# A change to a kernel

A Trainium2 kernel in raw Bass. Each change is traced through the code before it is run; then its result is given, and at the end why.

## The inputs

From the reference program:

~~~python
D_MODEL = 1024
BATCH = 1
SEQ = 512
DEPTH = 1
GRID_W = 64
CTX_LEN = 256
N_MIXERS = 4
EPS = 1e-6
N_MOD = 6
FNET_GROUPS = 4
FNET_GROUP_DIM = D_MODEL // FNET_GROUPS
NA_HEADS = 16
NA_HEAD_DIM = D_MODEL // NA_HEADS
NA_WIN_ROWS = 8
NA_WIN_COLS = 16
SG_CHUNK = 128
SG_GROUPS = 4
SG_DIM = D_MODEL
SG_GROUP_DIM = SG_DIM // SG_GROUPS
ATT_HEADS = 16
ATT_KV_HEADS = 4
ATT_GROUP = ATT_HEADS // ATT_KV_HEADS
ATT_HEAD_DIM = D_MODEL // ATT_HEADS
ATT_Q_BLOCK = 128
ROPE_THETA = 10000.0
FFN_DIM = 2816
FFN_CONV = 3
CONV_WIDTH = D_MODEL
CONV_K = 3
RET_HEADS = 4
RET_QK_DIM = D_MODEL // RET_HEADS
RET_V_DIM = 2 * RET_QK_DIM
RET_QK = RET_HEADS * RET_QK_DIM
RET_V = RET_HEADS * RET_V_DIM
CHUNK = 128
ROPE_BASE = 10000.0
D_FF = -(-8 * D_MODEL // (3 * 256)) * 256
IN_SIZES = (CONV_WIDTH, CONV_WIDTH, CONV_WIDTH, RET_QK, RET_QK, RET_V, RET_V, D_MODEL, D_MODEL)
N_IN = sum(IN_SIZES)
_drawn_inputs = setup_inputs
def setup_inputs(seed=0):
    out = dict(first_inputs(seed))
    for name, value in second_inputs(seed + 1).items():
        if name != "x":
            out[name + "_2"] = value
    return out
def setup_inputs(seed=0):
    import zlib
    import numpy as np
    out = dict(_drawn_inputs(seed))
    spreads = {}
    factors = {'b_mod': 3.503,
     'g_norm_mix': 8.0,
     'g_norm_ffn': 6.199,
     'b_ffn_conv': 21.598,
     'g_ret_2': 3.775}
    for name, (base, spread) in spreads.items():
        noise = np.random.default_rng([zlib.crc32(name.encode()), seed]).standard_normal(out[name].shape)
        drawn = base * np.exp(spread * noise) if base else spread * noise
        out[name] = jnp.asarray(drawn.astype(out[name].dtype))
    for name, factor in factors.items():
        out[name] = (out[name] * factor).astype(out[name].dtype)
    return out
~~~

## The kernel

This version passes the check below. Parts that the changes do not touch are left out, as marked.

~~~python
from contextlib import ExitStack
import numpy as np
import concourse.bass as bass
from concourse import mybir
P = 128
D = 1024
T = 512
KT = D // P
TT = T // P
FF = 2816
FT = FF // P
GROUP = 256
HEADS, QK, V = 4, 256, 512
QT, VT = QK // P, V // P
EPS = 1e-6
PANEL = 8 * P
RAW, SPLIT = 4, 2
MOD_STEPS = 2
# ... lines 19 to 24 stand in the diff
FNET = 0
UP = [FNET + KT, 0]
# ... lines 27 to 32 left out
ROUT = HEAD1 + (HEADS - 1) * HEADP
WO = ROUT + VT
# ... lines 35 to 40 stand in the diff
           ("w_ffn_conv", 3 * FT), ("b_ffn_conv", FT), ("g_mix_2", KT), ("w_conv_2", 3 * KT),
           ("g_ret_2", HEADS * VT), ("g_ffn_2", KT), ("g_final_2", KT)]
# ... lines 43 to 48 left out
S_XR, S_DFT, S_DFTD, S_U = 0, 8, 12, 14
S_CONV, S_RET, S_MERGE, S_Q, S_K, S_V, S_S = 0, 0, 4, 8, 10, 12, 16
def tables():
# ... lines 52 to 59 left out
    rope = np.stack([np.cos(ang), np.sin(ang)])
    relative = np.arange(REL)[None] - (TT - 1) * P - np.arange(P)[:, None]
    made = {"dft_tokens": dft_tokens, "dft_features": dft_features, "rope": rope, "relative": relative}
    return {n: np.ascontiguousarray(v.astype(np.float32)) for n, v in made.items()}
def build(nc, t, out):
    F32, F32R = mybir.dt.float32, mybir.dt.float32r
    ALU, ACT = mybir.AluOpType, mybir.ActivationFunctionType
    MUL, ADD, SUB = ALU.mult, ALU.add, ALU.subtract
    ds = bass.ds
    ctx = ExitStack()
    with ctx:
        def sb(name, shape, dt=F32):
            return ctx.enter_context(nc.sbuf_tensor(name, shape, dt))
        def sem(name):
            return ctx.enter_context(nc.semaphore(name))
        res = sb("res", [P, KT, T])
        act_hi, act_lo = sb("act_hi", [P, KT, T], F32R), sb("act_lo", [P, KT, T], F32R)
        wide_hi, wide_lo = sb("wide_hi", [P, FT, T], F32R), sb("wide_lo", [P, FT, T], F32R)
        gates = sb("gates", [P, 2 * KT, T])
        raw = sb("raw", [P, RAW, PANEL])
        w_hi, w_lo = sb("w_hi", [P, SPLIT, PANEL], F32R), sb("w_lo", [P, SPLIT, PANEL], F32R)
        tmp = sb("tmp", [P, 7, T])
        rope = sb("rope", [P, 2, T])
        decay = sb("decay", [P, REL])
        cols = sb("cols", [P, COLS - EARLY])
        lg = sb("lg", [P, 2 * HEADS])
        mod = sb("mod", [P, 6 * KT])
        gain_ffn, gain_12 = sb("gain_ffn", [P, KT]), sb("gain_12", [P, KT])
        small = sb("small", [P, 8, TT])
        eps, eps_squared, zero = sb("eps", [P, 1]), sb("eps_squared", [P, 1]), sb("zero", [P, 1])
        ones = sb("ones", [P, P])
        eps_ones = sb("eps_ones", [P, P])
        ps = ctx.enter_context(nc.psum_tensor("ps", [P, 8, T], F32))
# ... lines 93 to 102 left out
        def col(name, i=0):
            return cols[:, ds(i + AT[name] - EARLY, 1)]
# ... lines 105 to 110 left out
        def f32(ap):
            return ap.bitcast(F32)
# ... lines 113 to 125 left out
        def mod_acc(c):
            first = 2 if c in (1, 3) else 5
# ... lines 128 to 135 left out
        hi_made, split_done, panel_used = sem("hi_made"), sem("split_done"), sem("panel_used")
        consts_set = sem("consts_set")
        chain, act_chain = sem("chain"), sem("act_chain")
        silu_c_made, x_squared, x_std, x_rstd = sem("silu_c_made"), sem("x_squared"), sem("x_std"), sem("x_rstd")
        xr_hi_made, xr_made = sem("xr_hi_made"), sem("xr_made")
# ... lines 141 to 147 stand in the diff
        fnet_done, fnet_free = sem("fnet_done"), sem("fnet_free")
        res_squared, squares_added = sem("res_squared"), sem("squares_added")
        norm_summed, norm_std, norm_rstd = sem("norm_summed"), sem("norm_std"), sem("norm_rstd")
        normed, norm_hi_made = sem("normed"), sem("norm_hi_made")
        up_done, conv_step, silu_made, prod_made, prod_hi_made, wide_ready = (
# ... lines 153 to 161 stand in the diff
        v_done, v_summed, v_mean, v_hi_made, v_ready = (sem(n) for n in ("v_done", "v_summed", "v_mean", "v_hi_made", "v_ready"))
        s_done, s_decayed, s_hi_made, s_ready = (sem(n) for n in ("s_done", "s_decayed", "s_hi_made", "s_ready"))
# ... lines 164 to 174 stand in the diff
            def view(w, k):
                return w.rearrange("(k p) n -> p k n", k=k)
# ... lines 177 to 179 left out
            def panel(p, slot, src, blocks, first=False):
                if not first:
                    sp.wait_ge(split_done, p - RAW + 1)
                dst = raw[:, slot, :].rearrange("p (k n) -> p k n", k=blocks)
# ... lines 184 to 291 left out
            ret_out(HEADS - 1, ROUT, ROUT)
            w_o = view(t["w_o_2"], KT)
# ... lines 294 to 301 stand in the diff
        def _(pool):
            nc.gpsimd.memset(ones[:, :], 1.0).then_inc(consts_set, 1)
            nc.gpsimd.memset(zero[:, :], 0.0).then_inc(consts_set, 1)
            nc.gpsimd.memset(eps[:, :], EPS).then_inc(consts_set, 1)
            nc.gpsimd.memset(eps_squared[:, :], EPS * EPS).then_inc(consts_set, 1)
# ... lines 307 to 324 left out
            for p in range(RAW):
                split(p, p, p % SPLIT, 16, first=p < SPLIT)
                if p == SPLIT - 1:
                    for m in range(KT):
                        pool.wait_ge(f_hi_made, m + 1)
                        nc.gpsimd.tensor_tensor(act_lo[:, m, :], tmp[:, 1 + 2 * (m % 2), :], f32(act_hi[:, m, :]), SUB
                                                ).then_inc(f_ready, 1)
# ... lines 332 to 337 stand in the diff
            def product(o, w, wl, a, al, start, stop, opens=False):
                ins = mm(o, w, a, start=start, stop=False)
                if opens:
                    ins.then_inc(panel_used, 1)
# ... lines 342 to 345 left out
            def tile(o, p, two, a_hi, a_lo, ready=None, k=KT, part=0, parts=1):
                if part == 0:
                    pe.wait_ge(split_done, p + 1)
                for b in range(k):
                    if ready:
                        pe.wait_ge(ready[0], ready[1] + b + 1)
                    ins = product(o, *w_block(two, parts * b + part), a_hi[:, b, :], a_lo[:, b, :], b == 0, b == k - 1,
                                  opens=not (isinstance(p, int) and p == 0) and part == 0 and b == 0)
                return ins
            def dft_tokens(tiles):
                for k in range(TT):
                    if tiles[0] == 0:
                        pe.wait_ge(xr_made, k + 1)
                    for m in tiles:
                        ins = product(ps[:, m % 7, :], xr_hi[:, k, m * P:(m + 1) * P], xr_lo[:, k, m * P:(m + 1) * P],
# ... lines 361 to 363 left out
            def mod_sums(c):
# ... lines 365 to 367 left out
                for u in range(KT):
                    ins = mm(ps[:, 7, c * KT + u:c * KT + u + 1], mod_acc(c)[:, u * P:(u + 1) * P], ones[:, 0:1],
# ... lines 370 to 383 left out
            for m in range(KT):
# ... lines 385 to 390 left out
                for part, (c0, n) in enumerate(((0, half + 2), (half, half))):
                    for k in range(2):
                        sl = slice(part * GROUP + e * P, part * GROUP + (e + 1) * P)
                        ins = product(ps[:, 1 + 2 * (m % 3) + part, 0:n], wide_hi[:, S_DFTD + k, sl], wide_lo[:, S_DFTD + k, sl],
# ... lines 395 to 398 left out
            for m in range(KT):
                if m == 7:
                    pe.wait_ge(fnet_free, 1)
                tile(ps[:, m % 7, :], FNET + m, m % 2, act_hi, act_lo, (f_ready, 0) if m == 0 else None
                     ).then_inc(fnet_done, 1)
# ... lines 404 to 422 stand in the diff
                        pe.wait_ge(prod_made[f], j - 1)
# ... lines 424 to 429 stand in the diff
                    for u in range(2):
                        pair(i * 2 + u, u)
            def down_panel(f, q, k, two, p, order, start=False, stop=False, a0=None):
# ... lines 433 to 435 left out
                for n, (o, c) in enumerate(order):
                    a_hi, a_lo = (w[:, k * 2 + c, :] for w in (wide_hi, wide_lo))
                    ins = product(ps[:, 4 * q + o, :], *w_block(two, c * QUAD + o), a_hi, a_lo, start and c == 0, stop and c == 1,
# ... lines 439 to 454 left out
                    down_panel(f, q, DOWN - 2, (p + DOWN - 2) % 2, p + DOWN - 2, by_c)
                    down_panel(f, q, DOWN - 1, (p + DOWN - 1) % 2, p + DOWN - 1, by_o, stop=True)
# ... lines 457 to 469 stand in the diff
                for u in range(2):
                    conv_tiles(i * 2 + u, u)
            pe.wait_ge(mix_free, KT - 1)
            for g in range(4):
# ... lines 474 to 488 stand in the diff
                    order = [(a, c) for c in range(2) for a in range(TT)] if u < VT - 1 else [(a, c) for a in range(TT) for c in range(2)]
                    for n, (a, c) in enumerate(order):
# ... lines 491 to 493 left out
                        ins = product(ps[:, 4 + a, :], act_hi[:, k, sl], act_lo[:, k, sl], wh, wl, k == 0, k == KT - 1, opens=n == 0)
                        if u == VT - 1 and c == 1:
                            ins.then_inc(v_done, 1)
            def scores(h):
                pe.wait_ge(rot_ready, h * 2 * QT + 2 * QT)
                for a in range(TT):
                    sl = slice(a * P, (a + 1) * P)
                    for k in range(QT):
                        ins = product(ps[:, a, :], wide_hi[:, S_K + k, sl], wide_lo[:, S_K + k, sl],
                                      wide_hi[:, S_Q + k, :], wide_lo[:, S_Q + k, :], k == 0, k == QT - 1)
                    ins.then_inc(s_done, 1)
            def attend(h):
                pe.wait_ge(v_ready, h * TT + TT)
                for e in range(VT):
                    sl = slice(e * P, (e + 1) * P)
                    for k in range(TT):
                        if e == 0:
                            pe.wait_ge(s_ready, h * TT + k + 1)
                        ins = product(ps[:, 4 + e, :], wide_hi[:, S_V + k, sl], wide_lo[:, S_V + k, sl],
                                      wide_hi[:, S_S + k, :], wide_lo[:, S_S + k, :], k == 0, k == TT - 1)
                    ins.then_inc(o_done, 1)
            def head_gate(h, base):
# ... lines 516 to 522 stand in the diff
                        mm(ps[:, 2, :], ones[:, :], tmp[:, 5, :], start=True, stop=True).then_inc(o_summed, 1)
            def ret_out(h, base, n):
                for m in range(KT):
                    if m < 4:
# ... lines 527 to 533 stand in the diff
                               wide_lo[:, S_RET:S_RET + VT, :], (ret_ready, h * VT) if m == 0 else None,
                               k=VT, part=m % 2, parts=2)
                    ins.then_inc(mid_done, 1)
            head_projections(0, HEAD0)
            scores(0)
            for m in range(KT):
# ... lines 540 to 543 left out
                tile(ps[:, m % 4, :], HEAD0 + 2 * QT + VT + m, m % 2, wide_hi[:, S_CONV:S_CONV + KT, :],
                     wide_lo[:, S_CONV:S_CONV + KT, :], (mix_ready, 0) if m == 0 else None).then_inc(mid_done, 1)
            attend(0)
# ... lines 547 to 553 stand in the diff
                attend(h)
                head_gate(h, base + 2 * QT + 2 * VT)
            ret_out(HEADS - 1, ROUT, None)
            for m in range(KT):
                if m >= 4:
# ... lines 559 to 565 stand in the diff
        @block.scalar
        def _(act):
            do = nc.scalar.activation
            def hi_of(dst, src, made, **how):
                do(dst, src, ACT.Identity, **how).then_inc(made, 1)
# ... lines 571 to 602 left out
            for m in range(KT):
# ... lines 604 to 606 left out
                do(tmp[:, 2 * (m % 2), 0:T // 2], ps[:, 2 + 2 * (m % 3), 0:T // 2], ACT.Identity).then_inc(f_q_copied, 1)
# ... lines 608 to 610 left out
            act.wait_ge(dec_loaded, 16)
# ... lines 612 to 669 stand in the diff
                do(decay[:, :], decay[:, :], ACT.Exp).then_inc(decay_made, 1)
                for u in range(2 * QT):
                    act.wait_ge(rot_made, h * 2 * QT + u + 1)
                    hi_of(wide_hi[:, S_Q + u, :], tmp[:, 2 + u % 2, :], rot_hi_made)
# ... lines 674 to 681 left out
                for a in range(TT):
                    act.wait_ge(s_decayed, h * TT + a + 1)
                    hi_of(wide_hi[:, S_S + a, :], tmp[:, a % 2, :], s_hi_made)
                for e in range(VT):
                    act.wait_ge(o_done, h * VT + e + 1)
                    if e >= 2:
# ... lines 688 to 695 stand in the diff
                gate(0)
                act.wait_ge(o_summed, h + 1)
                do(tmp[:, 6, :], ps[:, 2, :], ACT.Sqrt, scale=1.0 / V, bias=eps[:, :]).then_inc(o_std, 1)
# ... lines 699 to 706 left out
            with act.Fori(1, HEADS) as h:
                head(h)
# ... lines 709 to 719 stand in the diff
            links = [0]
            def link(ins):
                links[0] += 1
                ins.then_inc(chain, 1)
                dve.wait_ge(chain, links[0])
# ... lines 725 to 785 left out
            for m in range(KT):
# ... lines 787 to 791 left out
                tt(f[:, T - 1:half:-1], even[:, 1:half], odd[:, 1:half], ADD).then_inc(f_made, 1)
# ... lines 793 to 795 left out
            mod_chunk(3)
# ... lines 797 to 809 stand in the diff
                stt(out=res[:, m, :], in0=ps[:, m % 7, :], scalar=mod[:, 2 * KT + m:2 * KT + m + 1], in1=res[:, m, :],
                    op0=MUL, op1=ADD).then_inc(fnet_free, 1)
                if m:
                    add_squares(0, m - 1)
                if m == 2:
                    mod_chunk(4)
# ... lines 816 to 848 stand in the diff
                        dve.wait_ge(conv_step[f], j * 3 + 1)
                        stt(out=c[:, 1:T], in0=g[:, 0:T - 1], scalar=w[0], in1=c[:, 1:T], op0=MUL, op1=ADD).then_inc(conv_step[f], 1)
# ... lines 851 to 865 stand in the diff
            dve.wait_ge(lg_exp, 1)
            u, s, s2, p = (lgt[:, i, :] for i in (1, 2, 3, 4))
            link(ts(s, u, 2.0, None, ADD))
            link(nc.vector.reciprocal(s2, s))
# ... lines 870 to 875 left out
            link(ts(s, dec, 0.0, None, ALU.min))
            link(stt(out=lg[:, :], in0=p, scalar=-2.0, in1=s, op0=MUL, op1=ADD))
            link(ts(lg[:, HEADS:], lg[:, HEADS:], -1.0, None, MUL))
            for m in range(KT):
# ... lines 880 to 913 stand in the diff
                dve.wait_ge(rel_loaded, h * 16 + 16)
                ts(tmp_wide, decay[:, :], 0.0, lg[:, ds(h, 1)], ALU.max, MUL).then_inc(rot_step, 1)
                dve.wait_ge(rot_step, h * 10 + 1)
                ts(decay[:, :], decay[:, :], 0.0, lg[:, ds(h + HEADS, 1)], ALU.min, MUL).then_inc(rot_step, 1)
# ... lines 918 to 940 left out
                for a in range(TT + 1):
                    if a < TT:
                        dve.wait_ge(s_done, h * TT + a + 1)
# ... lines 944 to 950 stand in the diff
                              s_hi_made, s_ready, h * TT + a)
                if isinstance(h, int):
                    for m in range(KT):
                        dve.wait_ge(mid_done, m + 1)
                        tt(gates[:, m, :], ps[:, m % 4, :], gates[:, m, :], MUL).then_inc(mid_free, 1)
                else:
                    merge(h - 1)
                for e in range(1, VT):
# ... lines 959 to 966 stand in the diff
                        op0=MUL, op1=MUL).then_inc(o_gated, 1)
                def scaled(e):
                    dve.wait_ge(o_rstd, h + 1)
                    dve.wait_ge(o_gated, h * VT + e + 1)
# ... lines 971 to 984 stand in the diff
                ret_lo(3)
            def merge(h, last=False):
                dve.wait_ge(ret_ready, h * VT + VT)
                dve.wait_ge(s_ready, h * TT + (TT if last else 2 * TT))
                for m in range(KT):
# ... lines 990 to 994 left out
                    tt(gates[:, m, :], gates[:, m, :], tmp[:, m % 2, :], ADD).then_inc(mid_added, 1)
                    if last:
                        lo_of(wide_lo[:, S_MERGE + m, :], gates[:, m, :], wide_hi[:, S_MERGE + m, :], merge_hi_made, merge_ready, m + 1)
# ... lines 998 to 1003 stand in the diff
            merge(HEADS - 1, last=True)
            dve.wait_ge(res_scaled, KT)
# ... lines 1006 to 1021 stand in the diff
    F32 = mybir.dt.float32
    nc = bacc.Bacc("TRN2", target_bir_lowering=False, num_devices=1, dynamic_dma_scratch_size=64)
    a = {n: np.asarray(v) for n, v in inputs.items()}
    arrays = {n: np.ascontiguousarray(a[n][0]) for n in (
# ... lines 1026 to 1038 left out
~~~

## The check

Each version is built for the chip and then run in the instruction-level simulator with its race detector on. The run must end, and the outputs must be finite and agree with the reference within bounds. A version can fail by a data race, a semaphore race, a deadlock, NaN or inf, wrong values, a read of memory that it has not written, or a refusal by the build. The simulator fills memory that was never written with NaN and refuses most reads of bytes that still belong to an earlier tile.

## Change 1, to the kernel above

~~~diff
--- before.py
+++ after.py
@@ -19,6 +19,7 @@
 MOD_LOADS = KT // MOD_STEPS
 MOD_AFTER = {2: 2, 4: 3, 7: 4}
 PAIR = 2
+OUT_POOL = 5
 QUAD = 4
 DOWN = FT // 2
 REL = T + (TT - 1) * P
@@ -35,6 +36,7 @@
 UP[1] = WO + KT
 DN[1] = UP[1] + PAIR * FT
 PANELS = DN[1] + 2 * DOWN
+ADDED = np.cumsum([0, KT - 2, KT - 1, KT - 1, KT - 2]).tolist()
 XC, GB, GC, WQ, WK, WV, GSW, GA, GR = np.cumsum([0, D, D, D, D, D, 2 * D, 2 * D, D]).tolist()
 VECTORS = [("c", KT), ("b_mod", 6 * KT), ("g_norm_mix", KT),
            ("g_norm_ffn", KT), ("g_final", KT),
@@ -141,7 +143,7 @@
         lg_exp, lg_made = sem("lg_exp"), sem("lg_made")
         mod_step, mod_summed, mod_read, u_scale_made = (
             sem(n) for n in ("mod_step", "mod_summed", "mod_read", "u_scale_made"))
-        res_scaled = sem("res_scaled")
+        res_scaled, keys_done, key_scale_made = sem("res_scaled"), sem("keys_done"), sem("key_scale_made")
         u_done, u0_copied, u_hi_made, u_made = sem("u_done"), sem("u0_copied"), sem("u_hi_made"), sem("u_made")
         f_ready, f_done, f_q_copied, f_made, f_hi_made = sem("f_ready"), sem("f_done"), sem("f_q_copied"), sem("f_made"), sem("f_hi_made")
         act_ready = sem("act_ready")
@@ -153,9 +155,9 @@
             [sem(f"{n}{f}") for f in range(2)]
             for n in ("up_done", "conv_step", "silu_made", "prod_made", "prod_hi_made", "wide_ready"))
         dn_done, dn_free = [sem("dn_done0"), sem("dn_done1")], [sem("dn_free0"), sem("dn_free1")]
-        mix_done, xc_copied, mix_step, mix_free, mix_hi_made, mix_ready = (
-            sem(n) for n in ("mix_done", "xc_copied", "mix_step", "mix_free", "mix_hi_made", "mix_ready"))
-        gate_done, gate_free = sem("gate_done"), sem("gate_free")
+        mix_done, mix_step, mix_free, mix_hi_made, mix_ready = (
+            sem(n) for n in ("mix_done", "mix_step", "mix_free", "mix_hi_made", "mix_ready"))
+        gate_done, gate_scaled, gate_free = sem("gate_done"), sem("gate_scaled"), sem("gate_free")
         decay_args, decay_made = sem("decay_args"), sem("decay_made")
         qk_done, rot_step, rot_made, rot_hi_made, rot_ready = (
             sem(n) for n in ("qk_done", "rot_step", "rot_made", "rot_hi_made", "rot_ready"))
@@ -164,11 +166,11 @@
         mid_done, mid_free, mid_added = sem("mid_done"), sem("mid_free"), sem("mid_added")
         o_done, o_squared, o_added, o_summed, o_std, o_rstd = (
             sem(n) for n in ("o_done", "o_squared", "o_added", "o_summed", "o_std", "o_rstd"))
-        gsw_done, gsw_silu, o_gated, ret_made, ret_hi_made, ret_ready = (
-            sem(n) for n in ("gsw_done", "gsw_silu", "o_gated", "ret_made", "ret_hi_made", "ret_ready"))
+        gsw_done, gsw_scaled, gsw_silu, o_gated, ret_made, ret_hi_made, ret_ready = (
+            sem(n) for n in ("gsw_done", "gsw_scaled", "gsw_silu", "o_gated", "ret_made", "ret_hi_made", "ret_ready"))
         merge_hi_made, merge_ready = sem("merge_hi_made"), sem("merge_ready")
         wo_done, wo_free = sem("wo_done"), sem("wo_free")
-        out_made, out_stored = sem("out_made"), sem("out_stored")
+        out_gained, out_made, out_made_pool, out_stored = (sem(n) for n in ("out_gained", "out_made", "out_made_pool", "out_stored"))
         block = ctx.enter_context(nc.Block())
         @block.sync
         def _(sp):
@@ -294,8 +296,9 @@
             for m in range(KT):
                 panel(WO + m, (WO + m) % RAW, w_o[:, :, m * P:(m + 1) * P], KT)
             ffn_panels(1, t["w_ff_down_2"])
-            for m in range(KT):
-                sp.wait_ge(out_made, m + 1)
+            made = {m: (out_made, m + 1) if m < OUT_POOL else (out_made_pool, m - OUT_POOL + 1) for m in range(KT)}
+            for m in (0, 1, 5, 2, 3, 6, 4, 7):
+                sp.wait_ge(*made[m])
                 sp.dma_start(out[m * P:(m + 1) * P, :], gates[:, m, :]).then_inc(out_stored, 16)
             sp.wait_ge(out_stored, 16 * KT)
         @block.gpsimd
@@ -332,6 +335,10 @@
             with pool.Fori(1, PANELS // RAW) as i:
                 for u in range(RAW):
                     split(i * RAW + u, u, u % SPLIT, i * 16 + 16)
+            for m in range(OUT_POOL, KT):
+                pool.wait_ge(out_gained, m + 1)
+                pool.wait_ge(norm_rstd, 4)
+                nc.gpsimd.tensor_tensor(gates[:, m, :], gates[:, m, :], tmp[:, 2, :], MUL).then_inc(out_made_pool, 1)
         @block.tensor
         def _(pe):
             mm = nc.tensor.matmul
@@ -404,19 +411,16 @@
                 if m in MOD_AFTER:
                     mod_sums(MOD_AFTER[m])
             def norm(n, banks):
-                pe.wait_ge(squares_added, (n + 1) * (KT - 2))
-                if len(banks) == 1:
-                    mm(ps[:, banks[0], :], ones[:, :], tmp[:, 0, :], start=True, stop=False)
+                pe.wait_ge(squares_added, ADDED[n + 1])
+                if len(banks) == 2:
+                    mm(ps[:, banks[1], :], ones[:, :], tmp[:, 1, :], start=True, stop=False)
+                    mm(ps[:, banks[1], :], eps_ones[:, :], tmp[:, 0, :], start=False, stop=True)
+                last = ADDED[n + 1] - ADDED[n] == KT - 1
+                ins = mm(ps[:, banks[0], :], ones[:, :], tmp[:, 0, :], start=True, stop=last)
+                if not last:
                     pe.wait_ge(res_squared, (n + 1) * KT)
-                    mm(ps[:, banks[0], :], ones[:, :], tmp[:, 1, :], start=False, stop=True).then_inc(norm_summed, 1)
-                else:
-                    mm(ps[:, banks[1], :], ones[:, :], tmp[:, 1, :], start=True, stop=False)
-                    mm(ps[:, banks[1], :], eps_ones[:, :], tmp[:, 0, :], start=False, stop=False)
-                    mm(ps[:, banks[0], :], ones[:, :], tmp[:, 0, :], start=True, stop=False)
-                    pe.wait_ge(res_squared, (n + 1) * KT)
-                    mm(ps[:, banks[1], :], ones[:, :], tmp[:, 3, :], start=False, stop=False)
-                    mm(ps[:, banks[1], :], eps_ones[:, :], tmp[:, 2, :], start=False, stop=True)
-                    mm(ps[:, banks[0], :], ones[:, :], tmp[:, 2, :], start=False, stop=True).then_inc(norm_summed, 1)
+                    ins = mm(ps[:, banks[0], :], ones[:, :], tmp[:, 1, :], start=False, stop=True)
+                ins.then_inc(norm_summed, 1)
             def ffn_up(f, act_base):
                 def pair(j, u, first=False):
                     if not first:
@@ -424,6 +428,8 @@
                     for s in range(PAIR):
                         tile(ps[:, 2 * u + s, :], j * PAIR + UP[f] + s, s, act_hi, act_lo,
                              (act_ready, act_base) if first and u + s == 0 else None).then_inc(up_done[f], 1)
+                        if f == 1 and first and u + s == 0:
+                            norm(2, [4])
                 for j in range(2):
                     pair(j, j, first=True)
                 with pe.Fori(1, FT // 2) as i:
@@ -457,13 +463,14 @@
             norm(0, [4])
             ffn_up(0, 0)
             ffn_down(0)
-            norm(1, [0, 1])
             def conv_tiles(j, u, first=False):
                 if not first:
                     pe.wait_ge(mix_free, j - 1)
                 for s in range(3):
                     tile(ps[:, (3 + 3 * u + s) % 8, :], j * 3 + MIX + s, (u + s) % 2, act_hi, act_lo,
                          (act_ready, KT) if first and u + s == 0 else None).then_inc(mix_done, 1)
+                    if first and u == 0 and s == 1:
+                        norm(1, [1, 2])
             for j in range(2):
                 conv_tiles(j, j, first=True)
             with pe.Fori(1, KT // 2) as i:
@@ -474,15 +481,20 @@
                 tile(ps[:, 1 + g, :], GATE + g, g % 2, act_hi, act_lo).then_inc(gate_done, 1)
             with pe.Fori(1, 2 * KT // 4) as i:
                 for u in range(4):
-                    pe.wait_ge(gate_free, i * 4 + u - 3)
+                    pe.wait_ge(gate_scaled, i * 4 + u - 3)
                     tile(ps[:, 1 + u, :], i * 4 + GATE + u, u % 2, act_hi, act_lo).then_inc(gate_done, 1)
             pe.wait_ge(mix_free, KT)
-            pe.wait_ge(gate_free, 2 * KT)
+            pe.wait_ge(gate_scaled, 2 * KT)
+            for a in range(TT):
+                ins = mm(ps[:, 7, a:a + 1], tmp[:, 4, a * P:(a + 1) * P], ones[:, 0:1], start=True, stop=True)
+            ins.then_inc(keys_done, 1)
             def head_projections(h, base):
                 for u in range(2 * QT):
                     if u == 2 * QT - 1 and not isinstance(h, int):
                         pe.wait_ge(ret_made, h * VT)
                     tile(ps[:, u, :], base + u, u % 2, act_hi, act_lo).then_inc(qk_done, 1)
+                if isinstance(h, int):
+                    pe.wait_ge(key_scale_made, 1)
                 for u in range(VT):
                     p = base + 2 * QT + u
                     pe.wait_ge(split_done, p + 1)
@@ -516,7 +528,7 @@
                 pe.wait_ge(mid_free, h * KT + KT)
                 for e in range(VT):
                     if e >= 2:
-                        pe.wait_ge(gsw_silu, h * VT + e - 1)
+                        pe.wait_ge(gsw_scaled, h * VT + e - 1)
                     tile(ps[:, e % 2, :], base + e, e % 2, act_hi, act_lo).then_inc(gsw_done, 1)
                     if e == 0:
                         pe.wait_ge(o_added, h * (VT - 1) + VT - 1)
@@ -527,7 +539,8 @@
                         if n is not None:
                             pe.wait_ge(s_decayed, h * TT + TT + m + 1)
                         elif m == 0:
-                            pe.wait_ge(gsw_silu, HEADS * VT)
+                            pe.wait_ge(gsw_scaled, HEADS * VT)
+                            pe.wait_ge(o_std, HEADS)
                     else:
                         pe.wait_ge(mid_free, (h + 1) * KT + m - 3)
                     ins = tile(ps[:, m % 4, :], base + m // 2, (m // 2) % 2, wide_hi[:, S_RET:S_RET + VT, :],
@@ -547,7 +560,8 @@
             head_gate(0, HEAD1 - VT)
             with pe.Fori(1, HEADS) as h:
                 base = h * HEADP + (HEAD1 - HEADP)
-                pe.wait_ge(gsw_silu, h * VT)
+                pe.wait_ge(gsw_scaled, h * VT)
+                pe.wait_ge(o_std, h)
                 head_projections(h, base)
                 scores(h)
                 ret_out(h - 1, base + 2 * QT + VT, 0)
@@ -559,7 +573,6 @@
                     pe.wait_ge(wo_free, m - 3)
                 tile(ps[:, 4 + m % 4, :], WO + m, m % 2, wide_hi[:, S_MERGE:S_MERGE + KT, :], wide_lo[:, S_MERGE:S_MERGE + KT, :],
                      (merge_ready, 0) if m == 0 else None).then_inc(wo_done, 1)
-            norm(2, [2])
             ffn_up(1, 2 * KT)
             ffn_down(1)
             norm(3, [0])
@@ -612,58 +625,63 @@
             do(lgt[:, 0, :], dec, ACT.Abs).then_inc(act_chain, 1)
             act.wait_ge(act_chain, 1)
             do(lgt[:, 1, :], lgt[:, 0, :], ACT.Exp, scale=-1.0).then_inc(lg_exp, 1)
-            def squares(n, free, two=False):
+            def load_sqrt():
                 do(small[:, 6, 0:1], eps[:, :], ACT.Sqrt)
-                for m in range(KT):
-                    act.wait_ge(free, m + 1)
-                    if m >= 2:
-                        act.wait_ge(squares_added, n * (KT - 2) + m - 1)
-                    if two:
-                        do(tmp[:, 1 if m == 0 else 3, :], res[:, m, :], ACT.Square, scale=col("g_final", m))
-                    do(tmp[:, 0 if m == 0 else 2 if two else 1, :], res[:, m, :], ACT.Square).then_inc(res_squared, 1)
-            def norm_hi(n, shift=False):
+            def square(n, m):
+                if m >= 2:
+                    act.wait_ge(squares_added, ADDED[n] + m - 1)
+                do(tmp[:, 0 if m == 0 else 1, :], res[:, m, :], ACT.Square).then_inc(res_squared, 1)
+            def square_both(m):
+                if m >= 3:
+                    act.wait_ge(squares_added, ADDED[1] + m - 2)
+                s = 0 if m == 0 else 2 if m % 2 else 5
+                do(tmp[:, s + 1, :], res[:, m, :], ACT.Square, scale=col("g_final", m))
+                do(tmp[:, s, :], res[:, m, :], ACT.Square).then_inc(res_squared, 1)
+            def gained_hi(m, gain):
+                hi_of(act_hi[:, m, :], res[:, m, :], norm_hi_made, scale=gain)
+            def std(n, dst, bank):
                 act.wait_ge(norm_summed, n + 1)
-                if n == 1:
-                    do(tmp[:, 2, :], ps[:, 1, :], ACT.Sqrt, scale=1.0 / D, bias=eps_squared[:, :]).then_inc(norm_std, 1)
-                    do(tmp[:, 3, :], ps[:, 0, :], ACT.Sqrt, scale=1.0 / D, bias=eps[:, :]).then_inc(norm_std, 1)
-                else:
-                    do(tmp[:, 2, :], ps[:, (4, None, 2, 0)[n], :], ACT.Sqrt, scale=1.0 / D, bias=eps[:, :]).then_inc(norm_std, 1)
-                if n < 3:
-                    for k in range(KT):
-                        act.wait_ge(normed, n * KT + k + 1)
-                        hi_of(act_hi[:, k, :], tmp[:, 5 + k % 2, :], norm_hi_made,
-                              **({"bias": mod[:, 3 * KT + k:3 * KT + k + 1]} if shift else {}))
+                do(dst, ps[:, bank, :], ACT.Sqrt, scale=1.0 / D, bias=eps[:, :]).then_inc(norm_std, 1)
             def ffn_gate(f):
                 def pair(j, u):
-                    if f == 0:
-                        act.wait_ge(conv_step[f], j * 3 + 3)
-                        do(tmp[:, 1, :], tmp[:, 0, :], ACT.Silu).then_inc(silu_made[f], 1)
-                    else:
-                        act.wait_ge(up_done[f], j * 2 + 1)
-                        do(tmp[:, 1, :], ps[:, 2 * u, :], ACT.Silu).then_inc(silu_made[f], 1)
+                    act.wait_ge(conv_step[f], j * 3 + 3 if f == 0 else j * 2 + 1)
+                    do(tmp[:, 1, :], tmp[:, 0, :], ACT.Silu).then_inc(silu_made[f], 1)
                     act.wait_ge(prod_made[f], j + 1)
                     do(wide_hi[:, j, :], tmp[:, 2, :], ACT.Identity
                        ).then_inc(prod_hi_made[f], 1)
                 with act.Fori(0, FT // 2) as i:
                     for u in range(2):
                         pair(i * 2 + u, u)
-            squares(0, fnet_free)
-            norm_hi(0, shift=True)
+            load_sqrt()
+            for m in range(KT):
+                act.wait_ge(fnet_free, m + 1)
+                square(0, m)
+            std(0, tmp[:, 2, :], 4)
+            for k in range(KT):
+                act.wait_ge(normed, k + 1)
+                hi_of(act_hi[:, k, :], tmp[:, 5 + k % 2, :], norm_hi_made, bias=mod[:, 3 * KT + k:3 * KT + k + 1])
             ffn_gate(0)
-            squares(1, dn_free[0], two=True)
-            norm_hi(1)
+            load_sqrt()
+            for m in range(KT):
+                act.wait_ge(dn_free[0], m + 1)
+                gained_hi(m, gain_12[:, m:m + 1])
+                if m < QUAD:
+                    square_both(m)
+            for m in range(QUAD, KT):
+                square_both(m)
+            act.wait_ge(norm_summed, 2)
+            do(tmp[:, 4, :], ps[:, 2, :], ACT.Sqrt, scale=1.0 / D, bias=eps_squared[:, :]).then_inc(norm_std, 1)
+            std(1, tmp[:, 6, :], 1)
             with act.Fori(0, KT // 2) as i:
                 for u in range(2):
                     j = i * 2 + u
-                    act.wait_ge(mix_done, j * 3 + 1)
-                    do(tmp[:, 0, :], ps[:, 3 + 3 * u, :], ACT.Identity).then_inc(xc_copied, 1)
                     act.wait_ge(mix_free, j + 1)
                     do(wide_hi[:, j + S_CONV, :], tmp[:, 3, :], ACT.Identity
                        ).then_inc(mix_hi_made, 1)
             with act.Fori(0, 2 * KT // 4) as i:
                 for u in range(4):
-                    act.wait_ge(gate_done, i * 4 + u + 1)
-                    do(gates[:, i * 4 + u, :], ps[:, 1 + u, :], ACT.Sigmoid
+                    act.wait_ge(gate_scaled, i * 4 + u + 1)
+                    do(gates[:, i * 4 + u, :], tmp[:, u, :], ACT.Sigmoid
                        ).then_inc(gate_free, 1)
             def head(h):
                 act.wait_ge(decay_args, h + 1)
@@ -688,8 +706,8 @@
                         act.wait_ge(o_added, h * (VT - 1) + e - 1)
                     do(tmp[:, 5 if e == 0 else 6, :], ps[:, 4 + e, :], ACT.Square).then_inc(o_squared, 1)
                 def gate(e):
-                    act.wait_ge(gsw_done, h * VT + e + 1)
-                    do(tmp[:, e, :], ps[:, e % 2, :], ACT.Silu).then_inc(gsw_silu, 1)
+                    act.wait_ge(gsw_scaled, h * VT + e + 1)
+                    do(tmp[:, e, :], tmp[:, e, :], ACT.Silu).then_inc(gsw_silu, 1)
                 def ret_hi(e):
                     act.wait_ge(ret_made, h * VT + e + 1)
                     hi_of(wide_hi[:, S_RET + e, :], tmp[:, e, :], ret_hi_made)
@@ -709,11 +727,21 @@
             for m in range(KT):
                 act.wait_ge(mid_added, (HEADS - 1) * KT + m + 1)
                 hi_of(wide_hi[:, S_MERGE + m, :], gates[:, m, :], merge_hi_made)
-            squares(2, wo_free)
-            norm_hi(2)
+            load_sqrt()
+            for m in range(KT):
+                act.wait_ge(wo_free, m + 1)
+                gained_hi(m, col("g_ffn_2", m))
+                square(2, m)
+            std(2, tmp[:, 4, :], 4)
             ffn_gate(1)
-            squares(3, dn_free[1])
-            norm_hi(3)
+            load_sqrt()
+            for m in range(KT):
+                act.wait_ge(dn_free[1], m + 1)
+                square(3, m)
+                if m:
+                    do(gates[:, m - 1, :], res[:, m - 1, :], ACT.Identity, scale=col("g_final_2", m - 1)).then_inc(out_gained, 1)
+            std(3, tmp[:, 2, :], 0)
+            do(gates[:, KT - 1, :], res[:, KT - 1, :], ACT.Identity, scale=col("g_final_2", KT - 1)).then_inc(out_gained, 1)
         @block.vector
         def _(dve):
             tt, ts, stt = nc.vector.tensor_tensor, nc.vector.tensor_scalar, nc.vector.scalar_tensor_tensor
@@ -797,13 +825,22 @@
             mod_columns(2, 3)
             dve.wait_ge(cols_loaded, 16)
             link(tt(gain_12[:, :], late_cols("g_final", KT), late_cols("g_mix_2", KT), MUL))
-            def add_squares(n, m, two=False):
+            def add_squares(n, m, both=False):
                 if m:
+                    s = 1 if not both else 2 if m % 2 else 5
                     dve.wait_ge(res_squared, n * KT + m + 1)
-                    if two:
-                        tt(tmp[:, 1, :], tmp[:, 1, :], tmp[:, 3, :], ADD)
-                    tt(tmp[:, 0, :], tmp[:, 0, :], tmp[:, 2 if two else 1, :], ADD).then_inc(squares_added, 1)
-                    dve.wait_ge(squares_added, n * (KT - 2) + m)
+                    if both:
+                        tt(tmp[:, 1, :], tmp[:, 1, :], tmp[:, s + 1, :], ADD)
+                    tt(tmp[:, 0, :], tmp[:, 0, :], tmp[:, s, :], ADD).then_inc(squares_added, 1)
+                    dve.wait_ge(squares_added, ADDED[n] + m)
+            def gained_lo(n, m, gain):
+                dve.wait_ge(norm_hi_made, n * KT + m + 1)
+                stt(out=act_lo[:, m, :], in0=res[:, m, :], scalar=gain, in1=f32(act_hi[:, m, :]), op0=MUL, op1=SUB
+                    ).then_inc(act_ready, 1)
+            def rstd(n, std, stds):
+                dve.wait_ge(norm_std, stds)
+                nc.vector.reciprocal(std, std).then_inc(norm_rstd, 1)
+                dve.wait_ge(norm_rstd, n + 1)
             dve.wait_ge(xt_loaded, 16)
             for m in range(KT):
                 dve.wait_ge(fnet_done, m + 1)
@@ -816,33 +853,11 @@
             mod_columns(3, 5)
             link(stt(out=gain_ffn[:, :], in0=mod[:, 4 * KT:5 * KT], scalar=1.0,
                      in1=late_cols("g_norm_ffn", KT), op0=ADD, op1=MUL))
-            def norm(n, gain, shift=False):
-                dve.wait_ge(norm_std, n + 1 + (n > 1))
-                rstd = tmp[:, 2, :]
-                nc.vector.reciprocal(rstd, rstd).then_inc(norm_rstd, 1)
-                dve.wait_ge(norm_rstd, n + 1)
-                for k in range(KT + 1):
-                    if k < KT:
-                        dst = tmp[:, 5 + k % 2, :] if n < 3 else gates[:, k, :]
-                        if n < 3 and k >= 2:
-                            dve.wait_ge(act_ready, n * KT + k - 1)
-                        stt(out=dst, in0=res[:, k, :], scalar=gain(k), in1=rstd, op0=MUL, op1=MUL
-                            ).then_inc(normed if n < 3 else out_made, 1)
-                    if k == 0 or n == 3:
-                        continue
-                    k -= 1
-                    dve.wait_ge(norm_hi_made, n * KT + k + 1)
-                    hi = f32(act_hi[:, k, :])
-                    if shift:
-                        stt(out=act_lo[:, k, :], in0=tmp[:, 5 + k % 2, :], scalar=mod[:, 3 * KT + k:3 * KT + k + 1], in1=hi,
-                            op0=ADD, op1=SUB).then_inc(act_ready, 1)
-                    else:
-                        tt(act_lo[:, k, :], tmp[:, 5 + k % 2, :], hi, SUB).then_inc(act_ready, 1)
             def ffn_product(f):
                 def pair(j, u):
-                    dve.wait_ge(up_done[f], j * 2 + 2 - (f == 0))
+                    dve.wait_ge(up_done[f], j * 2 + 1)
+                    g, value = ps[:, 2 * u, :], ps[:, 2 * u + 1, :]
                     if f == 0:
-                        g = ps[:, 2 * u, :]
                         w = [col("w_ffn_conv", j + FT * i) for i in range(3)]
                         c = tmp[:, 0, :]
                         ts(c, g, w[1], col("b_ffn_conv", j), MUL, ADD).then_inc(conv_step[f], 1)
@@ -851,15 +866,31 @@
                         dve.wait_ge(conv_step[f], j * 3 + 2)
                         stt(out=c[:, 0:T - 1], in0=g[:, 1:T], scalar=w[2], in1=c[:, 0:T - 1], op0=MUL, op1=ADD).then_inc(conv_step[f], 1)
                         dve.wait_ge(up_done[f], j * 2 + 2)
+                    else:
+                        tt(tmp[:, 0, :], g, tmp[:, 4, :], MUL).then_inc(conv_step[f], 1)
+                        dve.wait_ge(up_done[f], j * 2 + 2)
+                        tt(tmp[:, 3, :], value, tmp[:, 4, :], MUL).then_inc(conv_step[f], 1)
+                        dve.wait_ge(conv_step[f], j * 2 + 2)
+                        value = tmp[:, 3, :]
                     dve.wait_ge(silu_made[f], j + 1)
-                    tt(tmp[:, 2, :], ps[:, 2 * u + 1, :], tmp[:, 1, :], MUL).then_inc(prod_made[f], 1)
+                    tt(tmp[:, 2, :], value, tmp[:, 1, :], MUL).then_inc(prod_made[f], 1)
                     hi, lo = (w[:, j, :] for w in (wide_hi, wide_lo))
                     lo_of(lo, tmp[:, 2, :], hi, prod_hi_made[f], wide_ready[f], j + 1)
                     dve.wait_ge(wide_ready[f], j + 1)
                 with dve.Fori(0, FT // 2) as i:
                     for u in range(2):
                         pair(i * 2 + u, u)
-            norm(0, lambda k: gain_ffn[:, k:k + 1], shift=True)
+            rstd(0, tmp[:, 2, :], 1)
+            for k in range(KT + 1):
+                if k < KT:
+                    if k >= 2:
+                        dve.wait_ge(act_ready, k - 1)
+                    stt(out=tmp[:, 5 + k % 2, :], in0=res[:, k, :], scalar=gain_ffn[:, k:k + 1], in1=tmp[:, 2, :],
+                        op0=MUL, op1=MUL).then_inc(normed, 1)
+                if k:
+                    dve.wait_ge(norm_hi_made, k)
+                    stt(out=act_lo[:, k - 1, :], in0=tmp[:, 5 + (k - 1) % 2, :], scalar=mod[:, 3 * KT + k - 1:3 * KT + k],
+                        in1=f32(act_hi[:, k - 1, :]), op0=ADD, op1=SUB).then_inc(act_ready, 1)
             ffn_product(0)
             mod_chunk(5)
             mod_columns(5, 6)
@@ -880,34 +911,56 @@
                 dve.wait_ge(dn_done[0], m + 1)
                 stt(out=res[:, m, :], in0=ps[:, m, :], scalar=mod[:, 5 * KT + m:5 * KT + m + 1], in1=res[:, m, :],
                     op0=MUL, op1=ADD).then_inc(dn_free[0], 1)
-                if m:
-                    add_squares(1, m - 1, two=True)
-            norm(1, lambda k: gain_12[:, k:k + 1])
-            dve.wait_ge(norm_std, 3)
-            link(nc.vector.reciprocal(tmp[:, 3, :], tmp[:, 3, :]))
-            for k in range(KT):
-                stt(out=res[:, k, :], in0=res[:, k, :], scalar=col("g_final", k), in1=tmp[:, 3, :], op0=MUL, op1=MUL
-                    ).then_inc(res_scaled, 1)
+                if m < QUAD:
+                    gained_lo(1, m, gain_12[:, m:m + 1])
+                    add_squares(1, m, both=True)
+                elif m > QUAD:
+                    gained_lo(1, m - 1, gain_12[:, m - 1:m])
+            gained_lo(1, KT - 1, gain_12[:, KT - 1:KT])
+            for m in range(QUAD, KT):
+                add_squares(1, m, both=True)
+            scale, scale_squared = tmp[:, 4, :], tmp[:, 5, :]
+            rstd(1, scale, 2)
+            link(tt(scale_squared, scale, scale, MUL))
             with dve.Fori(0, KT // 2) as i:
                 for u in range(2):
                     j = i * 2 + u
-                    gb, gc = ps[:, (4 + 3 * u) % 8, :], ps[:, (5 + 3 * u) % 8, :]
+                    xc, gb, gc = (ps[:, (s + 3 * u) % 8, :] for s in (3, 4, 5))
                     w = [col("w_conv_2", j + KT * n) for n in range(3)]
+                    x, g, c = tmp[:, 0, :], tmp[:, 1, :], tmp[:, 2, :]
+                    dve.wait_ge(mix_done, j * 3 + 1)
+                    tt(x, xc, scale_squared, MUL).then_inc(mix_step, 1)
+                    dve.wait_ge(mix_step, j * 6 + 1)
                     dve.wait_ge(mix_done, j * 3 + 3)
-                    dve.wait_ge(xc_copied, j + 1)
-                    g, c = tmp[:, 1, :], tmp[:, 2, :]
-                    tt(g, gc, tmp[:, 0, :], MUL).then_inc(mix_step, 1)
-                    dve.wait_ge(mix_step, j * 4 + 1)
+                    tt(g, gc, x, MUL).then_inc(mix_step, 1)
+                    dve.wait_ge(mix_step, j * 6 + 2)
                     ts(c, g, w[1], None, MUL).then_inc(mix_step, 1)
-                    dve.wait_ge(mix_step, j * 4 + 2)
+                    dve.wait_ge(mix_step, j * 6 + 3)
                     stt(out=c[:, 1:T], in0=g[:, 0:T - 1], scalar=w[0], in1=c[:, 1:T], op0=MUL, op1=ADD).then_inc(mix_step, 1)
-                    dve.wait_ge(mix_step, j * 4 + 3)
+                    dve.wait_ge(mix_step, j * 6 + 4)
                     stt(out=c[:, 0:T - 1], in0=g[:, 1:T], scalar=w[2], in1=c[:, 0:T - 1], op0=MUL, op1=ADD).then_inc(mix_step, 1)
-                    dve.wait_ge(mix_step, j * 4 + 4)
-                    tt(tmp[:, 3, :], gb, c, MUL).then_inc(mix_free, 1)
+                    dve.wait_ge(mix_step, j * 6 + 5)
+                    tt(x, gb, c, MUL).then_inc(mix_step, 1)
+                    dve.wait_ge(mix_step, j * 6 + 6)
+                    tt(tmp[:, 3, :], x, scale, MUL).then_inc(mix_free, 1)
                     hi, lo = (x[:, j + S_CONV, :] for x in (wide_hi, wide_lo))
                     lo_of(lo, tmp[:, 3, :], hi, mix_hi_made, mix_ready, j + 1)
                     dve.wait_ge(mix_ready, j + 1)
+            dve.wait_ge(norm_std, 3)
+            link(nc.vector.reciprocal(tmp[:, 6, :], tmp[:, 6, :]))
+            for k in range(KT):
+                stt(out=res[:, k, :], in0=res[:, k, :], scalar=col("g_final", k), in1=tmp[:, 6, :], op0=MUL, op1=MUL
+                    ).then_inc(res_scaled, 1)
+            def gate_scale(g, u):
+                dve.wait_ge(gate_done, g + 1)
+                if not isinstance(g, int):
+                    dve.wait_ge(gate_free, g - 3)
+                tt(tmp[:, u, :], ps[:, 1 + u, :], scale, MUL).then_inc(gate_scaled, 1)
+            for g in range(4):
+                gate_scale(g, g)
+            with dve.Fori(1, 2 * KT // 4) as i:
+                for u in range(4):
+                    gate_scale(i * 4 + u, u)
             def head(h):
                 if not isinstance(h, int):
                     dve.wait_ge(ret_ready, h * VT)
@@ -944,7 +997,7 @@
                         if a >= 2:
                             dve.wait_ge(s_ready, h * TT + a - 1)
                         c0 = (TT - 1 - a) * P
-                        stt(out=tmp[:, a % 2, :], in0=ps[:, a, :], scalar=QK ** -0.5, in1=decay[:, c0:c0 + T],
+                        stt(out=tmp[:, a % 2, :], in0=ps[:, a, :], scalar=key_scale[:, a:a + 1], in1=decay[:, c0:c0 + T],
                             op0=MUL, op1=MUL).then_inc(s_decayed, 1)
                     if a:
                         lo_of(wide_lo[:, S_S + a - 1, :], tmp[:, (a - 1) % 2, :], wide_hi[:, S_S + a - 1, :],
@@ -959,8 +1012,9 @@
                     dve.wait_ge(o_squared, h * VT + e + 1)
                     tt(tmp[:, 5, :], tmp[:, 5, :], tmp[:, 6, :], ADD).then_inc(o_added, 1)
                     dve.wait_ge(o_added, h * (VT - 1) + e)
-                dve.wait_ge(o_std, h + 1)
-                nc.vector.reciprocal(tmp[:, 6, :], tmp[:, 6, :]).then_inc(o_rstd, 1)
+                def gsw(e):
+                    dve.wait_ge(gsw_done, h * VT + e + 1)
+                    tt(tmp[:, e, :], ps[:, e % 2, :], scale, MUL).then_inc(gsw_scaled, 1)
                 def gated(e):
                     dve.wait_ge(gsw_silu, h * VT + e + 1)
                     stt(out=tmp[:, e, :], in0=ps[:, 4 + e, :], scalar=col("g_ret_2", h * VT + e), in1=tmp[:, e, :],
@@ -971,14 +1025,20 @@
                     tt(tmp[:, e, :], tmp[:, e, :], tmp[:, 6, :], MUL).then_inc(ret_made, 1)
                 def ret_lo(e):
                     lo_of(wide_lo[:, S_RET + e, :], tmp[:, e, :], wide_hi[:, S_RET + e, :], ret_hi_made, ret_ready, h * VT + e + 1)
+                gsw(0)
+                dve.wait_ge(o_std, h + 1)
+                nc.vector.reciprocal(tmp[:, 6, :], tmp[:, 6, :]).then_inc(o_rstd, 1)
                 gated(0)
+                gsw(1)
                 gated(1)
                 scaled(0)
                 scaled(1)
+                gsw(2)
                 gated(2)
                 scaled(2)
                 ret_lo(0)
                 ret_lo(1)
+                gsw(3)
                 gated(3)
                 scaled(3)
                 ret_lo(2)
@@ -998,6 +1058,12 @@
             dve.wait_ge(rope_loaded, 16)
             dve.wait_ge(mix_ready, KT)
             dve.wait_ge(gate_free, 2 * KT)
+            key_scale = small[:, 3, :]
+            dve.wait_ge(keys_done, 1)
+            ts(key_scale, ps[:, 7, 0:TT], QK ** -0.5 / P, None, MUL).then_inc(key_scale_made, 1)
+            for s in range(2):
+                ins = tt(rope[:, s, :], rope[:, s, :], scale, MUL)
+            link(ins)
             head(0)
             with dve.Fori(1, HEADS) as h:
                 head(h)
@@ -1006,16 +1072,19 @@
             for m in range(KT):
                 dve.wait_ge(wo_done, m + 1)
                 tt(res[:, m, :], ps[:, 4 + m % 4, :], res[:, m, :], ADD).then_inc(wo_free, 1)
-                if m:
-                    add_squares(2, m - 1)
-            norm(2, lambda k: col("g_ffn_2", k))
+                gained_lo(2, m, col("g_ffn_2", m))
+                add_squares(2, m)
+            rstd(2, tmp[:, 4, :], 4)
             ffn_product(1)
             for m in range(KT):
                 dve.wait_ge(dn_done[1], m + 1)
                 tt(res[:, m, :], ps[:, m, :], res[:, m, :], ADD).then_inc(dn_free[1], 1)
                 if m:
                     add_squares(3, m - 1)
-            norm(3, lambda k: col("g_final_2", k))
+            rstd(3, tmp[:, 2, :], 5)
+            for m in range(OUT_POOL):
+                dve.wait_ge(out_gained, m + 1)
+                tt(gates[:, m, :], gates[:, m, :], tmp[:, 2, :], MUL).then_inc(out_made, 1)
 def kernel(**inputs):
     from concourse import bacc
     from concourse.bass_utils import run_bass_kernel_spmd
~~~

### Trace

1. Hunks in order.
- Constants: `OUT_POOL = 5`, `ADDED` = [0, 6, 13, 20, 26].
- Semaphores: `keys_done`, `key_scale_made`, `gate_scaled`, `gsw_scaled`, `out_gained`, `out_made_pool` are added and `xc_copied` goes.
- SP: output stores in the order 0, 1, 5, 2, 3, 6, 4, 7.
- Pool: rows 5 to 7 of `gates` times `tmp[:, 2]`.
- PE: `norm` rewritten; `norm(1, [1, 2])` moves inside the first conv tiles and `norm(2, [4])` inside `ffn_up(1)`; the gate and gsw waits change; a key-scale matmul goes into bank 7.
- ACT: hi halves are made from unnormalised `res`; `square_both` uses tmp 0 to 3, 5 and 6; Sigmoid and Silu read SBUF.
- DVE: `gained_lo`, `rstd`, scaling of conv, gates and gsw by `tmp[:, 4]`, `rope` scaled, `key_scale` in `small[:, 3, :]`.

2. Do the square counts agree with `ADDED`? Norm 0 adds m = 1..6, giving 6. Norm 1 adds 1..7, giving 13. Norm 2 adds 1..7, giving 20. Norm 3 adds 1..6, giving 26. For norms 0 and 3 `last` is False and PE adds tmp 1 after `res_squared`; for 1 and 2 `last` is True. The counts match.

3. Does `square_both` overwrite a live slot? m=0 fills tmp 0 and 1, m=1 fills 2 and 3, m=2 fills 5 and 6. m=3 refills 2 and 3 after `squares_added` >= 6+1, which m=1's add raises. m=7 waits for 11, m=5's add. Each refill follows its reader, so the slots hold.

4. Standard deviations: norm 0 makes `norm_std` 1, tmp 4 makes 2, tmp 6 makes 3, norm 2 makes 4 and norm 3 makes 5. The waits are `rstd(1, scale, 2)`, then 3, 4 and 5. tmp 6's last square reader precedes `squares_added` 13, then PE, then `norm_summed` 2. This agrees.

5. Which PSUM banks did the moved `norm(1, ...)` protect? Formerly PE ran `norm(1, [0, 1])` between `ffn_down(0)` and the conv tiles, with `pe.wait_ge(res_squared, (n + 1) * KT)`, meaning 16. ACT raised the last square only after `dn_free[0]` reached 8, so every DVE read of a down bank preceded it. Also `act_ready` for norm 1 came only after that norm. Both orderings are removed.

6. Now the first conv tile runs straight after `ffn_down(0)`. For u=0, s=0 the bank is (3+0+0)%8 = 3, and `tile` waits `act_ready` >= KT + b + 1, block by block. At b=0 the value is 9, and the first product has `start` true, so bank 3 is overwritten there.
- Who raises the ninth `act_ready`? `gained_lo(1, 0)`, inside DVE's down loop at m=0.
- Who reads bank 3? `stt(out=res[:, m, :], in0=ps[:, m, :], ...)` at m=3, three trips later. b=1 waits for 10 (trip 1), b=2 for 11 (trip 2), b=3 for 12, raised by `gained_lo(1, 3)`, after the read. So the products of b=0, 1 and 2 are allowed before DVE's read of bank 3.

7. Does another wait close it? PE also passes `split_done`, raised by the Pool splitting chain, which shows no dependence on DVE's down loop. Quads 4*q+o suggest banks 0 to 3 finish before 4 to 7, so the read would usually be long past. That is timing: `dn_done` runs from PE to DVE, and PE's finishing of quad 1 proves nothing about DVE. `dn_free[0]` is waited on by ACT in the printed lines, and before the first product ACT's result returns to PE only through `act_ready`, again at 9. Part of `ffn_down` is left out; no printed PE line waits for `dn_free`. The Trainium skill's PSUM page says that engines must be semaphore-guarded by bank and quadrant, and that a TensorE write meeting a VectorE read there is not arbitrated.

8. The other conv banks: s=1 in bank 4 follows s=0's b=7 wait of 16, and `gained_lo(1, 7)` comes after every down read. Banks 5, 6, 7, 0, and norm's 1 and 2, therefore follow. Bank 3 alone is exposed.

9. Does moving `norm(1)` deadlock? After s=1 PE waits for 13. ACT needs only `dn_free` and adds; DVE needs only `dn_done[0]`, `norm_hi_made` and squares. Neither needs the later conv tiles, so PE proceeds.

10. Conv loop: `mix_step` rises 6 per trip, with waits j*6+1 to j*6+6; j=0 gives 1..6 and j=7 gives 43..48. `gb` is read before step 6, and `mix_free` follows. x takes scale squared, its product with raw gc is then correct per token, and gb gets scale last. Both order and arithmetic hold.

11. Gates: g=4 waits for `gate_free` 1, so Sigmoid has read tmp 0. PE waits for `gate_scaled` 1 before refilling bank 1. The key matmul contracts 128 equal rows, so `QK ** -0.5 / P` restores the scale; bank 7 is free by `mix_free` 8 and refilled only after `key_scale_made`. Scaled `rope` covers q and k, `key_scale` covers v's token factor.

12. Heads: tmp 4 must survive them. Printed uses are tmp 0 to 3, 5 and 6; `tmp_wide` and the rotation temporaries are left out. ACT's order of `gate(3)` against `ret_hi(0)` is left out too; DVE puts `gsw(3)` after `ret_lo(1)`, so that order matters but cannot be decided here.

13. Second FFN and tail: `norm(2, [4])` waits for 20, after wo's bank 4 reads. First up bank 0 follows the merge reads through `merge_ready`. Pool waits for `out_gained` m+1 and `norm_rstd` 4, and touches SBUF only. These are ordered.

14. Weighing: the one shown fault is bank 3, written by PE at `act_ready` 9 while DVE's m=3 read is guaranteed only by 12. Real timing would hide it and values would probably stay right, so the failure rests on the race detector, or on a left-out wait being absent. The forecast is a data race on PSUM bank 3 at the first conv tile.

Verdict before the run: it fails with a data race (chance of passing: 40 in 100).

### Result

The version failed with a data race.

~~~text
PsumBankConflict: PSUM bank conflict (core 0): PE WRITE(ps) and the earlier DVE READ(ps) both use PSUM bank 3, partitions 0-31, and nothing orders them: the earlier instruction is DVE instruction #270 and engine PE is only synchronized with DVE instructions through #261.
Prior Instruction I-5650 : DVE TensorScalarPtr wait:S[dn_done0]>=4 out=[dt.float32@res_set+1536:[[4096, 128], [1, 512]]] in=[dt.float32@ps_set+1536:[[4096, 128], [1, 512]], dt.float32@mod_set+43:[[48, 128], [1, 1]], dt.float32@res_set+1536:[[4096, 128], [1, 512]]] op0=AluOpType.mult reverse0=False op1=AluOpType.add reverse1=False apply_transpose=False is_tensor_scalar_addr=False is_scalar_tensor_tensor=True is_tensor_tensor_scan=False negate_second_output=False  update:S[dn_free0]++1
Current Instruction I-1905 :  PE Matmult wait:S[act_ready]>=9 out=[dt.float32@ps_set+1536:[[4096, 128], [1, 512]]] in=[dt.float32r@act_hi_set:[[4096, 128], [1, 512]], dt.float32r@w_hi_set:[[2048, 128], [1, 128]]] start_tensor_calc=True stop_tensor_calc=False tile_size=(128, 128) tile_position=(0, 0)  update:S[panel_used]++1
~~~

## Trying a fix

Step 6 found it: Matmult I-1905 writes bank 3 at act_ready 9, DVE #261's increment, while I-5650, #270, reads that bank at m=3. The repair can make PE wait for dn_free[0] 4 before conv; bank 3 alone is exposed.

~~~diff
--- before.py
+++ after.py
@@ -464,4 +464,5 @@
             ffn_up(0, 0)
             ffn_down(0)
+            pe.wait_ge(dn_free[0], QUAD)
             def conv_tiles(j, u, first=False):
                 if not first:
~~~

The fourth dn_free[0] increment belongs to the bank 3 read itself, and PE has finished every down product by then, so no cycle arises. Banks 4 to 7, 0, 1 and 2 stay behind act_ready 16. Counts are unchanged. The early stop may have hidden a fault in the heads: left-out users of tmp 4, or ACT's gate order against gsw(3), which would deadlock if gate(3) precedes ret_hi(1). Chance of passing: 76 in 100.

The patched version passed the check.

The run confirms the ordering and, in the simulator only, since the patched version was not run on a chip, that the heads' waits do not deadlock. The patch cures the fault and gives up only the overlap of the first conv products with the earlier down trips. The forecast's "PE has finished every down product by then" is too strong: they are issued ahead of the wait. The printed code shows no second place to mend.

## Why change 1 failed

The rule comes from the PSUM page of the Trainium skill: a TensorE write and a VectorE read of one bank and quadrant at once are not arbitrated and raise `PSUM_COLLISION`. Before the change, `norm(1, [0, 1])` and its wait for all squares put every down read ahead of the conv tiles. If the two accesses overlap on a chip, the read can return wrong data and the run ends with status 1004 (not run). If the write lands before the read, `res` takes conv products in place of the down sum.

The trace in hindsight. The forecast of a data race on bank 3 was right, and step 6 decided it. Step 7's search for another closing wait is borne out by the run, although part of `ffn_down` is left out. Step 14's "Real timing would hide it" is unsupported: the report shows that an order is missing, and says nothing of a chip's timing.

Step 8's finding that only bank 3 is exposed fits the one-line repair. Step 12 left open whether tmp 4 survives the heads and how ACT's gate order meets `gsw(3)`; the patched version, which keeps those lines, settles both for the simulator only.

To carry over. When a norm is moved behind matmuls that it used to precede, and its ready counts are now raised inside the loop that drains PSUM, compare the count which the first matmul into each bank waits for with the trip that reads that bank.
